# A change to a kernel

A Trainium2 kernel in raw Bass. Each change is traced through the code before it is run; then its result is given, and at the end why.

## The inputs

From the reference program:

~~~python
D_MODEL = 1024
BATCH = 1
SEQ = 512
DEPTH = 2
N_MIXERS = 2
N_GDN_LAYERS = (DEPTH + 1) // 2
N_DIFF_LAYERS = DEPTH // 2
GDN_HEADS = 8
GDN_DK = 128
GDN_DV = 128
GDN_QK = GDN_HEADS * GDN_DK
GDN_V = GDN_HEADS * GDN_DV
GDN_CONV = 4
GDN_CHUNK = 64
GDN_IN = 2 * GDN_QK + 2 * GDN_V + 2 * GDN_HEADS
DIFF_HEADS = 8
DIFF_HD = D_MODEL // (2 * DIFF_HEADS)
DIFF_IN = 3 * D_MODEL
DIFF_Q_BLOCK = 128
ROPE_THETA = 10000.0
FFN_HIDDEN = 2816
FFN_CONV = 3
DEEPNORM_ALPHA = (2.0 * DEPTH) ** 0.25
DEEPNORM_BETA = (8.0 * DEPTH) ** -0.25
LN_EPS = 1e-5
RMS_EPS = 1e-6
kernel_name = "hybrid_gdn_diffattn_convffn_deepnorm"
_drawn_inputs = setup_inputs
def setup_inputs(seed: int = 0) -> dict:
    key = jax.random.key(seed)
    ks = jax.random.split(key, 24)
    f32 = jnp.float32
    nrm = lambda k, shape, s: jax.random.normal(k, shape, f32) * s
    x = jax.random.normal(ks[0], (BATCH, SEQ, D_MODEL), f32)
    offset = jax.random.randint(ks[1], (BATCH, 1), 0, 4096, dtype=jnp.int32)
    positions = offset + jnp.arange(SEQ, dtype=jnp.int32)[None, :]
    ng, nd = N_GDN_LAYERS, N_DIFF_LAYERS
    conv_ch = 2 * GDN_QK + GDN_V
    dt = jnp.exp(jax.random.uniform(ks[2], (ng, GDN_HEADS), f32, math.log(1e-3), math.log(1e-1)))
    return {
        "x": x,
        "positions": positions,
        "gdn_w_in": nrm(ks[3], (ng, D_MODEL, GDN_IN), D_MODEL ** -0.5),
        "gdn_conv_w": nrm(ks[4], (ng, GDN_CONV, conv_ch), GDN_CONV ** -0.5),
        "gdn_a_log": jnp.log(jax.random.uniform(ks[5], (ng, GDN_HEADS), f32, 1.0, 16.0)),
        "gdn_dt_bias": dt + jnp.log(-jnp.expm1(-dt)),
        "gdn_norm_w": 1.0 + nrm(ks[6], (ng, GDN_DV), 0.02),
        "gdn_w_out": nrm(ks[7], (ng, GDN_V, D_MODEL), GDN_V ** -0.5 * DEEPNORM_BETA),
        "diff_w_in": nrm(ks[8], (nd, D_MODEL, DIFF_IN), D_MODEL ** -0.5),
        "diff_lam_q1": nrm(ks[9], (nd, DIFF_HD), 0.1),
        "diff_lam_k1": nrm(ks[10], (nd, DIFF_HD), 0.1),
        "diff_lam_q2": nrm(ks[11], (nd, DIFF_HD), 0.1),
        "diff_lam_k2": nrm(ks[12], (nd, DIFF_HD), 0.1),
        "diff_subln_w": 1.0 + nrm(ks[13], (nd, 2 * DIFF_HD), 0.02),
        "diff_w_out": nrm(ks[14], (nd, D_MODEL, D_MODEL), D_MODEL ** -0.5 * DEEPNORM_BETA),
        "ffn_w_up": nrm(ks[15], (DEPTH, D_MODEL, 2 * FFN_HIDDEN), D_MODEL ** -0.5),
        "ffn_conv_w": nrm(ks[16], (DEPTH, FFN_CONV, 2 * FFN_HIDDEN), FFN_CONV ** -0.5),
        "ffn_conv_b": nrm(ks[17], (DEPTH, 2 * FFN_HIDDEN), 0.01),
        "ffn_w_down": nrm(ks[18], (DEPTH, FFN_HIDDEN, D_MODEL), FFN_HIDDEN ** -0.5 * DEEPNORM_BETA),
        "ln_mix_g": 1.0 + nrm(ks[19], (DEPTH, D_MODEL), 0.02),
        "ln_mix_b": nrm(ks[20], (DEPTH, D_MODEL), 0.01),
        "ln_ffn_g": 1.0 + nrm(ks[21], (DEPTH, D_MODEL), 0.02),
        "ln_ffn_b": nrm(ks[22], (DEPTH, D_MODEL), 0.01),
    }
def setup_inputs(seed=0):
    import zlib
    import numpy as np
    out = dict(_drawn_inputs(seed))
    spreads = {}
    factors = {'gdn_norm_w': 24.165,
     'diff_lam_q1': 34.724,
     'diff_lam_k1': 50.096,
     'diff_lam_k2': 33.04,
     'diff_subln_w': 24.876,
     'ffn_conv_b': 8.0,
     'ln_mix_b': 3.1,
     'ln_ffn_b': 3.054,
     'diff_lam_q2': 8.0}
    for name, (base, spread) in spreads.items():
        noise = np.random.default_rng([zlib.crc32(name.encode()), seed]).standard_normal(out[name].shape)
        drawn = base * np.exp(spread * noise) if base else spread * noise
        out[name] = __import__('jax').numpy.asarray(drawn.astype(out[name].dtype))
    for name, factor in factors.items():
        out[name] = (out[name] * factor).astype(out[name].dtype)
    return out
~~~

## The kernel

This version passes the check below. Parts that the changes do not touch are left out, as marked.

~~~python
from contextlib import ExitStack
import itertools
import math
import numpy as np
import concourse.bass as bass
from concourse import mybir
F32 = mybir.dt.float32
F32R = mybir.dt.float32r
BF16 = mybir.dt.bfloat16
I32 = mybir.dt.int32
ALU = mybir.AluOpType
ACT = mybir.ActivationFunctionType
AX = mybir.AxisListType
ds = bass.ds
P = 128
T = 512
# ... lines 17 to 19 left out
HEADS = 8
# ... lines 21 to 34 left out
WS = 4
BASE = 8
NB = P // BASE
LEVELS = [8, 16, 32, 64]
GDN_AHEAD = HEADS - 1
ATT_AHEAD = HEADS - 2
ATT_FILL = [(1, 0, 0), (7, 0, 1), (8, 0, 2), (9, 0, 3), (10, 1, 0), (11, 1, 1), (12, 1, 2), (13, 1, 3), (14, 0, 4),
            (14, 1, 4), (15, 0, 5), (15, 1, 5)]
HELD = WS
OUT_BANKS = [[(0, 1), (2, 3), (4, 6), (5, 7)], [(0, 1), (2, 3), (4, 5), (6, 7)], [(0, 1), (4, 5), (6, 7), (2, 3)],
             [(0, 1), (2, 3), (4, 5), (6, 7)]]
TURN_BANKS = [OUT_BANKS[1], OUT_BANKS[0], OUT_BANKS[1], OUT_BANKS[2]]
UP_BANKS = [(0, 1, 2, 3), (0, 1, 4, 5)]
POOL_TB = [0, 2, 0, 2]
C_GDN_IN = 0
C_GDN_OUT = C_GDN_IN + 4 * HEADS
C_UP = [C_GDN_OUT + HEADS, 0]
C_DOWN = [C_UP[0] + 2 * JT, 0]
C_V = C_DOWN[0] + JT
C_QK = C_V + KT
C_ATT_OUT = C_QK + 2 * HEADS
C_UP[1] = C_ATT_OUT + HEADS
C_DOWN[1] = C_UP[1] + 2 * JT
CHUNKS = C_DOWN[1] + JT
T_GDN_IN = 0
T_UP = [T_GDN_IN + 4 * HEADS, 0]
T_QK = T_UP[0] + 2 * JT
T_UP[1] = T_QK + 2 * HEADS
# ... lines 63 to 76 stand in the diff
                     "q exp", "k exp", "v silu"])
ID, ID_N = numbered(["q1", "q2", "k1", "k2", "v1", "v2", "q norm", "k norm"])
TWO_PI = 2.0 * math.pi
def two_pi_parts():
    rest, parts = TWO_PI, []
    for bits in (7, 15, 23):
        step = 2.0 ** (2 - bits)
        part = math.floor(rest / step) * step
        parts.append(part)
        rest -= part
    return parts + [float(np.float32(rest))]
ROUND = 1.5 * 2.0 ** 23
def build(nc, a):
    ctx = ExitStack()
    with ctx:
        def sb(name, shape, dt=F32):
            return ctx.enter_context(nc.sbuf_tensor(name, shape, dt))
        def sem(name):
            return ctx.enter_context(nc.semaphore(name))
        x_tok = sb("x_tok", [P, NT, D])
        x_hi = sb("x_hi", [P, KT, T], F32R)
        x_lo = sb("x_lo", [P, KT, T], F32R)
        y_at = nc.sbuf_base
        sb("scratch", [P, KT, T])
        raw = sb("raw", [P, RAW, SLOT])
        w_hi = sb("w_hi", [P, WS, SLOT], F32R)
        w_lo = sb("w_lo", [P, WS, SLOT], F32R)
# ... lines 104 to 111 left out
        after = sb("after", [P, P])
        level = sb("level", [P, len(LEVELS) + 1, P])
        same = sb("same", [P, P])
        place_in = sb("place_in", [P, BASE])
        Lc = sb("Lc", [P, NT, BASE])
# ... lines 117 to 141 left out
        uh_at = y_at + (KT * T + RAW * SLOT + 2 * SLOT * WS) * 4
# ... lines 143 to 164 left out
        PB, ROW, KD, ER, DT, DD, LT, TM, TT, RW, RV, QD = (pair(n, i) for i, n in enumerate(
            ["PB", "ROW", "KD", "ER", "DT", "DD", "LT", "TM", "TT", "RW", "RV", "QD"]))
        WN, AT, LM = ROW, DT, DD
# ... lines 168 to 189 left out
        def chunk_at(c):
            for base, hi, lo in ((C_GDN_OUT, gdn_hi, gdn_lo), (C_ATT_OUT, att_hi, att_lo)):
                if base + WS <= c < base + HEADS:
                    return hi[c - base - WS], lo[c - base - WS]
            return w_hi[:, c % WS, :], w_lo[:, c % WS, :]
        bank = [ctx.enter_context(nc.psum_tensor(f"bank{i}", [P, T], F32)) for i in range(8)]
        def X(e, i):
            return bank[2 + 3 * e + i]
# ... lines 198 to 216 left out
        d_pe, d_dve, d_act, d_pool = sem("d_pe"), sem("d_dve"), sem("d_act"), sem("d_pool")
# ... lines 218 to 224 left out
        def halves(x, s, h):
            return x.rearrange("p (b h j) -> p b h j", h=2, j=s)[:, :, h, :]
# ... lines 227 to 249 left out
        def split_hi(act, base, it, r):
            s = (base + r) % WS
            act.wait_ge(raw_loaded[(base + r) % RAW], 16 * ((base + r) // RAW + WS // RAW * it + 1))
            if not (isinstance(it, int) and base + WS * it + r < WS):
                act.wait_ge(chunk_done, base + WS * it + r - WS + 1)
            nc.scalar.activation(w_hi[:, s, :], raw[:, (base + r) % RAW, :], ACT.Copy).then_inc(hi_ready, 1)
        def split_lo(dve, base, it, r):
            s = (base + r) % WS
            dve.wait_ge(hi_ready, base + WS * it + r + 1)
            nc.vector.tensor_tensor(w_lo[:, s, :], raw[:, (base + r) % RAW, :], w_hi[:, s, :].bitcast(F32),
                                    ALU.subtract).then_inc(lo_ready, 1)
        def hold_hi(act, c, free):
            act.wait_ge(raw_loaded[c % RAW], 16 * (c // RAW + 1))
            act.wait_ge(*free)
            nc.scalar.activation(chunk_at(c)[0][:, :], raw[:, c % RAW, :], ACT.Copy).then_inc(hi_ready, 1)
        def hold_lo(dve, c):
            dve.wait_ge(hi_ready, c + 1)
            hi, lo = chunk_at(c)
            nc.vector.tensor_tensor(lo[:, :], raw[:, c % RAW, :], hi[:, :].bitcast(F32),
# ... lines 269 to 277 left out
        def _(sp):
            def load(base, it, r, src, first=False):
                if not first:
                    sp.wait_ge(lo_ready, base + WS * it + r - RAW + 1)
# ... lines 282 to 284 left out
            def load_gdn(it, r, first=False):
                tile = ORDER[r % 4] * HEADS + r // 4
                load(C_GDN_IN, 2 * it, r, tile_of(w_gdn, (2 * it + tile) * P), first)
# ... lines 288 to 300 left out
            load_gdn(0, 0, first=True)
# ... lines 302 to 306 left out
            load_gdn(0, 1, first=True)
# ... lines 308 to 328 left out
            def load_row(h):
                if h == 0:
                    sp.wait_ge(rows_stored, 16 * NT)
                if h >= 2:
                    sp.wait_ge(d_pe, 1 + (h - 2) * PE_N + PE_AT["v3"])
# ... lines 334 to 341 left out
            for c in range(5, 4 * HEADS + 1):
                if c < 4 * HEADS:
                    load_gdn(c // 8, c % 8)
                else:
                    load_rows(C_GDN_OUT, a["gdn_w_out"][0], 0)
                if c % 4 == 0:
                    load_row(c // 4 - 1)
            for k in range(1, HEADS):
                load_rows(C_GDN_OUT + k, a["gdn_w_out"][0], k)
# ... lines 351 to 383 left out
        def _(pool):
# ... lines 385 to 389 left out
            def select(view, op, fill, base, pattern, cm):
                made(nc.gpsimd.affine_select(out=view, in_=view, compare_op=op, fill=fill, base=base,
# ... lines 392 to 415 left out
            for i, s in enumerate(LEVELS):
# ... lines 417 to 433 left out
            with pool.Fori(0, PAIRS) as it:
                for e in BOTH:
                    h = 2 * it + e
                    from_act = 1 + h * ACT_N
                    pool.wait_ge(d_dve, 1 + h * DVE_N)
                    pool.wait_ge(d_act, from_act + ACT_AT["er"])
# ... lines 440 to 442 left out
                    pool.wait_ge(d_dve, D_DVE0 + h * DVE_N + DVE_AT["A"])
                    nc.gpsimd.tensor_tensor(AT[e][:, :, :], AT[e][:, :, :], rep(upto[:, :]),
                                            ALU.mult).then_inc(d_pool, 1)
            def affine(i):
                for tb in range(POOL_TB[i]):
# ... lines 448 to 453 left out
                    nc.gpsimd.tensor_tensor(y, y, gb[:, 1, :], ALU.add).then_inc(ln_pool, 1)
# ... lines 455 to 474 left out
        def _(act):
            def hi(j, tb):
                for half in range(2):
                    act.wait_ge(turned, stage_x(j, tb, half))
                    nc.scalar.activation(tokens(x_hi, tb, half), turned_bank(j, tb, half), ACT.Copy).then_inc(x_hi_ready, 1)
            act.wait_ge(eps_ready, 1)
            nc.scalar.activation(small[:, 9:10], eps[:, 1:2], ACT.Copy)
            hi(0, 0)
            hi(0, 1)
            split_hi(act, 0, 0, 0)
            hi(0, 2)
            hi(0, 3)
            act.wait_ge(wab_loaded, 16)
            act.wait_ge(wab_zero, 2)
            nc.scalar.activation(wab_hi[:, :, 0:2 * HEADS], w_ab[:, :, :], ACT.Copy).then_inc(wab_act, 1)
# ... lines 490 to 498 left out
            nc.scalar.activation(abT[0:2 * HEADS, :], bank[2][0:2 * HEADS, :], ACT.Copy).then_inc(abT_act, 1)
# ... lines 500 to 515 left out
            nc.scalar.activation(gcol_t[0:NT * HEADS, :], bank[2][0:NT * HEADS, 192:192 + P], ACT.Copy).then_inc(ab_act, 1)
            gate(0, 0)
            act.wait_ge(taps_ready, 1)
            def tap(h, r):
                act.wait_ge(chunk_done, 4 * h + r + 1)
                act.wait_ge(in_act, 1 + IA_N * h + (IA["q silu"] if r == 3 else 0))
                nc.scalar.activation(scr[:, r % 2, :], bank[r % 2][:, :], ACT.Copy,
                                     scale=gcw(3, (r - 1) * 8 + h)).then_inc(in_act, 1)
            def silu(h, e, r):
# ... lines 525 to 527 left out
                if r < 3:
                    act.wait_ge(in_act, 1 + IA_N * h + IA["qk"[r - 1] + " silu"])
                    nc.scalar.activation(sq_qk[r - 1][:, :], dst[:, :], ACT.Square).then_inc(in_act, 1)
            def norm_ln(h, e, i):
                act.wait_ge(in_sums, 2 * h + i + 1)
                nc.scalar.activation(sq_qk[i][:, :], X(e, i)[:, :], ACT.Ln, bias=bias_rms).then_inc(in_act, 1)
            def norm_exp(h, i):
                act.wait_ge(in_act, 1 + IA_N * h + IA["qk"[i] + " ln"])
                nc.scalar.activation(sq_qk[i][:, :], sq_qk[i][:, :], ACT.Exp, scale=-0.5).then_inc(in_act, 1)
            def differences(h, e):
                act.wait_ge(d_dve, 1 + h * DVE_N)
                act.wait_ge(row_loaded[e], 8 * (h - e) + 16)
                for dst, col, sign, key in ((DD, neg_col, 1.0, "DDr"), (DT, gcol, -1.0, "DTr")):
                    for n in range(NT):
                        ins = nc.scalar.activation(dst[e][:, n, :], ROW[e][:, n, :], ACT.Relu,
                                                   bias=col[:, n, ds(h, 1)], scale=sign)
                    ins.then_inc(d_act, 1)
            def decays(h, e):
                for dst, key in ((DD, "DDr"), (DT, "DTr")):
                    act.wait_ge(d_act, 1 + h * ACT_N + ACT_AT[key])
                    nc.scalar.activation(dst[e][:, :, :], dst[e][:, :, :], ACT.Exp, scale=-1.0).then_inc(d_act, 1)
                for n in range(NT):
                    ins = nc.scalar.activation(ER[e][:, n, :], ROW[e][:, n, :], ACT.Exp, bias=gmid[:, n, ds(h, 1)])
                ins.then_inc(d_act, 1)
            def step(h, e, more, first=False):
                def v3(b):
                    return b[:, :].rearrange("p (n t) -> p n t", n=NT)
                def pe(name):
                    act.wait_ge(d_pe, 1 + h * PE_N + PE_AT[name])
                if not first:
                    differences(h, e)
                    decays(h, e)
                if not more:
                    split_hi(act, C_GDN_IN, h, 7)
                silu(h, e, 3)
                pe("lt")
                nc.scalar.activation(LT[e][:, :, :], v3(X(e, 0)), ACT.Copy).then_inc(d_act, 1)
                if more:
                    split_hi(act, C_GDN_IN, h, 7)
                    gate(h + 1, 1 - e)
# ... lines 568 to 580 stand in the diff
                nc.scalar.activation(S_V[e][:, 1, :], X(e, 1)[:, 0:P], ACT.Copy).then_inc(d_act, 1)
                pe("w")
                nc.scalar.activation(WN[e][:, :, :], v3(X(e, 0)), ACT.Copy, scale=-1.0).then_inc(d_act, 1)
                if more:
                    silu(h + 1, 1 - e, 2)
                for n in range(1, NT):
                    pe(f"v{n}")
                    nc.scalar.activation(S_V[e][:, 1, :], X(e, 1)[:, n * P:(n + 1) * P], ACT.Copy).then_inc(d_act, 1)
                    if more and n < 3:
                        norm_ln(h + 1, 1 - e, n - 1)
                pe("o")
                nc.scalar.activation(PB[e][:, :, :].rearrange("p n t -> p (n t)"), X(e, 2)[:, :],
                                     ACT.Square).then_inc(d_act, 1)
                if more:
                    tap(h + 1, 3)
                rms = LT[e][:, :, :].rearrange("p n t -> p (n t)")
                pe("ms")
                nc.scalar.activation(rms, X(e, 0)[:, :], ACT.Ln, bias=bias_rms).then_inc(d_act, 1)
                if more:
                    norm_exp(h + 1, 0)
                    norm_exp(h + 1, 1)
                act.wait_ge(d_act, 1 + h * ACT_N + ACT_AT["ln"])
                nc.scalar.activation(rms, rms, ACT.Exp, scale=-0.5).then_inc(d_act, 1)
            tap(0, 1)
# ... lines 605 to 618 left out
            step(0, 0, True, first=True)
# ... lines 620 to 630 left out
            def mixer_out(l):
# ... lines 632 to 637 left out
                hi(j, 0)
                hi(j, 1)
# ... lines 640 to 643 left out
                hi(j, 2)
                hi(j, 3)
            def split_up(l, r):
# ... lines 647 to 649 left out
                nc.scalar.activation(w_hi[:, c % WS, :], raw[:, c % RAW, :], ACT.Copy).then_inc(hi_ready, 1)
            def down(l):
# ... lines 652 to 664 left out
                if l == 0:
                    hi(j, 0)
                deviation(i, 2)
                if l == 0:
                    hi(j, 1)
# ... lines 670 to 672 left out
                if l == 0:
                    hi(j, 2)
                    hi(j, 3)
            def ffn(l):
                def tiles(it):
                    for r in range(4):
# ... lines 679 to 691 left out
                        else:
                            act.wait_ge(f_dve, 1 + 4 * p + 3)
                            nc.scalar.activation(u_hi[:, ds(2 * it + s, 1), :].rearrange("p a t -> p (a t)"), acc,
                                                 ACT.Copy).then_inc(f_act, 1)
# ... lines 696 to 703 left out
            for tb in range(NT):
                for half in range(2):
                    wait_done(act, ST_V, tb, half)
                    nc.scalar.activation(v_tok[:, tb, half * T:(half + 1) * T], bank[2 * tb + half][:, :],
                                         ACT.Copy).then_inc(v_out, 1)
            act.wait_ge(lam_dve, LAM_DVE)
            def take(g, kind):
# ... lines 711 to 713 left out
                nc.scalar.activation(qk_raw[kind][:, :], bank[kind][:, :], ACT.Copy,
                                     scale=(HD ** -0.5 if kind == 0 else 1.0)).then_inc(bank_read[kind], 1)
            def step(it, r):
                h = 2 * it + r
                more = not (isinstance(h, int) and h == HEADS - 1)
# ... lines 719 to 725 left out
                def turned_p(qb):
                    W = (qb + 1) * P
                    act.wait_ge(t_pe, 1 + h * TP_N + TP["turn", qb])
                    nc.scalar.activation(PTs[qb % 2][:, 0:W], bank[2][:, 0:W], ACT.Copy).then_inc(t_act, 1)
# ... lines 730 to 735 left out
                if not more:
# ... lines 737 to 739 left out
                if more:
                    take(h + 1, 0)
                else:
                    split_hi(act, C_QK, it, 2 * r + 5)
                    hold_hi(act, C_ATT_OUT + 4, (v_head, HEADS))
                exps(3)
                turned_p(2)
                if more:
                    split_hi(act, C_QK, it, 2 * r + 4)
                else:
                    hold_hi(act, C_ATT_OUT + 5, (v_head, HEADS))
                turned_p(3)
                if not more:
                    hold_hi(act, C_ATT_OUT + 6, (rope_head, R_DVE0 + RD_N * h + RD["kr"]))
                    hold_hi(act, C_ATT_OUT + 7, (rope_head, R_DVE0 + RD_N * h + RD["kr"]))
                if more:
# ... lines 756 to 761 left out
            def out_hi(h):
                act.wait_ge(n_pe, h + 1)
                nc.scalar.activation(u_hi[:, ds(h, 1), :].rearrange("p a t -> p (a t)"), bank[3][:, :], ACT.Copy,
# ... lines 765 to 778 left out
        def _(dve):
# ... lines 780 to 782 left out
            for i, s in enumerate([*bank_read, in_act, in_dve, d_pe, d_dve, d_act, d_pool, f_act, f_dve,
                                   t_pe, t_dve, t_act, rope_head]):
                start = D_DVE0 if s is d_dve else R_DVE0 if s is rope_head else 1
                nc.vector.memset(scr[:, 0, i:i + 1], 0.0).then_inc(s, start)
            nc.vector.memset(eps[:, 1:2], LN_EPS).then_inc(eps_ready, 1)
            def lo(j, tb):
# ... lines 789 to 792 left out
            lo(0, 0)
            lo(0, 1)
            split_lo(dve, 0, 0, 0)
            lo(0, 2)
            lo(0, 3)
# ... lines 798 to 803 left out
            nc.vector.tensor_reduce(place_in[:, :], ident[:, :].rearrange("p (b j) -> p j b", j=BASE), AX.X,
                                    ALU.add).then_inc(place_ready, 1)
# ... lines 806 to 813 left out
            nc.vector.tensor_tensor(a_in, a_in, row, ALU.add).then_inc(ab_dve, 1)
# ... lines 815 to 818 left out
            nc.vector.tensor_scalar(ab[:, 1, :, HEADS:], ab[:, 1, :, HEADS:], 1.0, F32_MAX, ALU.add,
# ... lines 820 to 823 left out
            nc.vector.tensor_tensor(a_in, a_in, z, ALU.add).then_inc(ab_dve, 1)
# ... lines 825 to 835 left out
            def tap(h, r, j):
# ... lines 837 to 842 left out
                ins = nc.vector.scalar_tensor_tensor(acc[:, sh:T], bank[r % 2][:, 0:T - sh], gcw(3 - sh, i * 8 + h),
                                                     acc[:, sh:T], ALU.mult, ALU.add)
                ins.then_inc(in_dve if j < 2 else bank_read[r % 2], 1)
            def norms(h, e):
                for i, name in enumerate("qk"):
# ... lines 848 to 851 left out
            def spread(e):
                return TT[e][:, 0:2, :].rearrange("p a (b m j) -> p (a b) m j", m=BASE, j=BASE)
            def solve(h, e):
                def own(name):
                    dve.wait_ge(d_dve, D_DVE0 + h * DVE_N + DVE_AT[name])
                rows_of = X(1 - e, 2)[:, 0:NT * BASE * BASE].rearrange("p (n m j) -> p n m j", m=BASE, j=BASE)
                dve.wait_ge(d_pe, 1 + h * PE_N + PE_AT["bc"])
                nc.vector.scalar_tensor_tensor(Tc[:, :, :], rows_of[:, :, BASE - 1, :], place_in[:, BASE - 1:BASE],
                                               place_in[:, :].unsqueeze(1).to_broadcast([P, NT, BASE]), ALU.mult,
                                               ALU.add).then_inc(d_dve, 1)
                before = "c0"
                for m in range(BASE - 2, 0, -1):
                    own(before)
                    nc.vector.tensor_tensor(step_c[:, :, 0:m], rows_of[:, :, m, 0:m],
                                            Tc[:, :, m:m + 1].to_broadcast([P, NT, m]), ALU.mult).then_inc(d_dve, 1)
                    own(f"c{m}")
                    nc.vector.tensor_tensor(Tc[:, :, 0:m], Tc[:, :, 0:m], step_c[:, :, 0:m], ALU.add).then_inc(d_dve, 1)
                    before = f"a{m}"
            def step(h, e, more):
                def pe(name):
                    dve.wait_ge(d_pe, 1 + h * PE_N + PE_AT[name])
                def own(name):
                    dve.wait_ge(d_dve, D_DVE0 + h * DVE_N + DVE_AT[name])
                def act(name):
                    dve.wait_ge(d_act, 1 + h * ACT_N + ACT_AT[name])
                def v3(b):
                    return b[:, :].rearrange("p (n t) -> p n t", n=NT)
                def rep(mask):
                    return mask.unsqueeze(1).to_broadcast([P, NT, P])
                def bc(t):
                    return t[:, :, ds(h, 1)].to_broadcast([P, NT, P])
                def masked(i):
                    pe(f"P{LEVELS[i]}")
                    nc.vector.tensor_tensor(PB[e][:, :, :], v3(X(e, 0)), rep(level[:, i + 1, :]),
                                            ALU.mult).then_inc(d_dve, 1)
                def added(i):
                    s = LEVELS[i]
                    if i < len(LEVELS) - 1:
# ... lines 890 to 898 stand in the diff
                own("L")
                nc.vector.tensor_tensor(TM[e][:, :, :], LM[e][:, :, :], rep(level[:, 0, :]), ALU.mult).then_inc(d_dve, 1)
                own("Lb")
                nc.vector.tensor_reduce(Lc[:, :, :], TM[e][:, :, :].rearrange("p n (b j) -> p n j b", j=BASE), AX.X,
                                        ALU.add).then_inc(d_dve, 1)
                own("Lc")
# ... lines 905 to 913 stand in the diff
                own(SOLVE[-1])
                nc.vector.tensor_tensor(TM[e][:, :, :].rearrange("p n (b j) -> p n b j", j=BASE),
# ... lines 916 to 921 stand in the diff
                nc.vector.tensor_tensor(KD[e][:, :, :], v3(X(e, 2)), bc(kdecs), ALU.mult).then_inc(d_dve, 1)
                if more:
                    split_lo(dve, C_GDN_IN, h, 7)
                    tap(h + 1, 1, 0)
                added(0)
                pe("vt")
                nc.vector.tensor_tensor(RV[e][:, :, :], v3(X(1 - e, 2)), bc(beta), ALU.mult).then_inc(d_dve, 1)
                if not more:
                    hold_lo(dve, C_GDN_OUT + 4)
                masked(1)
                if more:
                    tap(h + 1, 1, 1)
                added(1)
                if more:
                    tap(h + 1, 1, 2)
                else:
                    hold_lo(dve, C_GDN_OUT + 5)
                masked(2)
                if more:
                    split_lo(dve, C_GDN_IN, h, 8)
                else:
                    hold_lo(dve, C_GDN_OUT + 6)
                added(2)
                if more:
# ... lines 946 to 948 left out
                if not more:
                    hold_lo(dve, C_GDN_OUT + 7)
                if more:
                    for j in range(3):
                        tap(h + 1, 2, j)
                for n in range(NT - 1):
                    pe(f"S{n}")
                    S, new = S_V[e][:, 0, :], X(e, 0)[:, n * P:(n + 1) * P]
                    if n == 0:
                        nc.vector.tensor_copy(S, new).then_inc(d_dve, 1)
                        if more:
                            split_lo(dve, C_GDN_IN, h, 10)
                    else:
                        own(f"S{n - 1}")
                        nc.vector.scalar_tensor_tensor(S, S, ER[e][:, n, P - 1:P], new, ALU.mult,
                                                       ALU.add).then_inc(d_dve, 1)
                if more:
# ... lines 966 to 968 left out
                out, slot = TM[e][:, :, :].rearrange("p n t -> p (n t)"), ds(h, 1)
                u = u_hi[:, slot, :].rearrange("p a t -> p (a t)")
                dve.wait_ge(d_act, 1 + h * ACT_N + ACT_AT["rms"])
                nc.vector.tensor_tensor(TM[e][:, :, :], v3(X(e, 2)), LT[e][:, :, :], ALU.mult).then_inc(d_dve, 1)
                own("o1")
                nc.vector.scalar_tensor_tensor(out, out, gdn_nw, gT[e][:, :], ALU.mult, ALU.mult).then_inc(d_dve, 1)
                own("og")
                nc.vector.tensor_copy(u, out).then_inc(d_dve, 1)
                own("hi")
                nc.vector.tensor_tensor(u_lo[:, slot, :].rearrange("p a t -> p (a t)"), out, u.bitcast(F32),
                                        ALU.subtract).then_inc(d_dve, 1)
# ... lines 980 to 1001 left out
            def stats(i, tb):
                def own(*key):
                    dve.wait_ge(ln_dve, LN[i, *key])
                for half in range(2):
# ... lines 1006 to 1008 left out
                    nc.vector.scalar_tensor_tensor(z, z, ALPHA, psum, ALU.mult,
                                                   ALU.add).then_inc(ln_dve, 1)
# ... lines 1011 to 1016 left out
            def scaled(i, tb):
# ... lines 1018 to 1028 left out
                for half in range(2):
                    c = slice(half * T, (half + 1) * T)
                    nc.vector.scalar_tensor_tensor(y[:, c], y[:, c], rstd, gb[:, 1, c], ALU.mult,
                                                   ALU.add).then_inc(ln_dve, 1)
            def split(c):
                split_lo(dve, c, 0, 0)
            def mixer_out(l):
# ... lines 1036 to 1041 left out
                lo(j, 0)
                split(C_UP[l] + 1)
                lo(j, 1)
# ... lines 1045 to 1050 left out
                lo(j, 2)
                lo(j, 3)
            def table(t, shift, k):
                dve.wait_ge(rope_dve, k)
                nc.vector.tensor_scalar(turns[:, :], ang[:, :], 1.0 / TWO_PI, shift, ALU.mult, ALU.add).then_inc(rope_dve, 1)
                dve.wait_ge(rope_dve, k + 1)
                nc.vector.tensor_scalar(turns[:, :], turns[:, :], ROUND, ROUND, ALU.add, ALU.subtract).then_inc(rope_dve, 1)
                src = ang
                for i, part in enumerate(two_pi_parts()):
                    dve.wait_ge(rope_dve, k + 2 + i)
                    nc.vector.scalar_tensor_tensor(t[:, :], turns[:, :], -part, src[:, :], ALU.mult,
                                                   ALU.add).then_inc(rope_dve, 1)
                    src = t
                dve.wait_ge(rope_dve, k + 6)
                nc.vector.tensor_scalar(t[:, :], t[:, :], shift * TWO_PI, 3.1415925, ALU.add, ALU.min).then_inc(rope_dve, 1)
# ... lines 1066 to 1072 left out
            def lambda_sums():
# ... lines 1074 to 1078 left out
                nc.vector.tensor_reduce(small[:, 0:2], lamp[:, :, :], AX.X, ALU.add).then_inc(lam_dve, 1)
            def lambda_rest():
# ... lines 1081 to 1083 left out
                nc.vector.tensor_scalar(neg_lam, small[:, 6:7], -LAM_INIT, None, ALU.add).then_inc(lam_dve, 1)
                dve.wait_ge(vec_ready, 4)
                nc.vector.tensor_scalar(att_w, att_nw, (1.0 - LAM_INIT) * SMALL, None, ALU.mult).then_inc(lam_dve, 1)
            def down(l):
# ... lines 1088 to 1103 left out
                if l == 0:
                    lo(j, 0)
                stats(i, 2)
                scaled(i, 2)
                if l == 0:
                    lo(j, 1)
# ... lines 1110 to 1115 left out
                if l == 0:
                    lo(j, 2)
                    lo(j, 3)
            def ffn(l):
                def tiles(it):
                    for r in range(4):
# ... lines 1122 to 1130 left out
                        nc.vector.scalar_tensor_tensor(acc[:, 1:T], b[:, 0:T - 1], fcw(l, 1, t),
                                                       acc[:, 1:T], ALU.mult, ALU.add).then_inc(f_dve, 1)
                        dve.wait_ge(f_dve, 1 + n0 + 1)
                        nc.vector.scalar_tensor_tensor(acc[:, 2:T], b[:, 0:T - 2], fcw(l, 0, t),
                                                       acc[:, 2:T], ALU.mult,
                                                       ALU.add).then_inc(bank_read[r % 2], 1)
# ... lines 1137 to 1155 left out
            def rope(g, kind):
                name = "qk"[kind]
# ... lines 1158 to 1163 left out
                nc.vector.tensor_tensor(dst[:, :], rope1[kind][:, :], rope2[kind][:, :], ALU.add).then_inc(rope_head, 1)
# ... lines 1165 to 1178 left out
            def out_lo(h):
                slot = ds(h, 1)
                dve.wait_ge(n_act, NA_N * h + NA["hi"])
# ... lines 1182 to 1184 left out
            def step(it, r):
                h = 2 * it + r
                first = isinstance(h, int) and h == 0
                more = not (isinstance(h, int) and h == HEADS - 1)
                def own(*key):
                    dve.wait_ge(t_dve, 1 + h * TD_N + TD[key])
                def maxima(qb):
                    for c in range(2):
                        dve.wait_ge(t_pe, 1 + h * TP_N + TP["sc", qb, c])
                        nc.vector.tensor_reduce(att_col[:, qb % 2, 0, c:c + 1],
                                                bank[4 + 2 * (qb % 2) + c][:, 0:(qb + 1) * P], AX.X,
                                                ALU.max, negate=True).then_inc(t_dve, 1)
                def mix(qb):
# ... lines 1198 to 1204 left out
                    nc.vector.scalar_tensor_tensor(Pm[qb % 2][:, 0:W], e0, col[:, 2, 0:1], e1, ALU.mult,
                                                   ALU.add).then_inc(t_dve, 1)
                rope(h, 1)
                if not first:
                    row_factor(h - 1)
                maxima(0)
                if not first:
# ... lines 1212 to 1214 left out
                if not first:
# ... lines 1216 to 1219 left out
                if not more:
# ... lines 1221 to 1224 left out
                if not more:
                    hold_lo(dve, C_ATT_OUT + 4)
                mix(3)
                if more:
# ... lines 1229 to 1235 left out
                if not more:
                    hold_lo(dve, C_ATT_OUT + 6)
                dve.wait_ge(n_act, NA_N * h + NA["sq"])
                nc.vector.tensor_reduce(att_rms[:, 0, :], att_sq[:, :].rearrange("p (n d) -> p n d", n=NT), AX.X,
                                        ALU.add).then_inc(n_dve, 1)
# ... lines 1241 to 1254 left out
        def _(pe):
            def turn(j, tb):
# ... lines 1257 to 1263 left out
            for tb in range(NT):
                pe.wait_ge(x_loaded[tb], 16)
                turn(0, tb)
            def tile(base, it, it_tile, r, t):
                pe.wait_ge(lo_ready, base + WS * it + r + 1)
                pe.wait_ge(bank_read[t % 2], it_tile + 1)
                s = (base + r) % WS
                for k in range(KT):
                    block_products(t % 2, s, k, k == KT - 1)
            def unit(i, tb, k, c, K, hi, lo, held, done):
                pe.wait_ge(lo_ready, c + 1)
                tok, (high, low) = slice(tb * P, (tb + 1) * P), chunk_at(c)
                for half in range(2):
                    out, cols = bank[OUT_BANKS[i][tb][half]][:, :], slice(half * T, (half + 1) * T)
                    nc.tensor.matmul(out, hi[:, k, tok], high[:, cols], start=(k == 0), stop=False)
                    nc.tensor.matmul(out, hi[:, k, tok], low[:, cols], start=False, stop=False)
                    ins = nc.tensor.matmul(out, lo[:, k, tok], high[:, cols], start=False, stop=(k == K - 1))
# ... lines 1281 to 1284 left out
            def block_products(b, s, k, last, cols=slice(0, T)):
                hi, lo = (w[:, s, k * P:(k + 1) * P] for w in (w_hi, w_lo))
                out = bank[b][:, cols]
                nc.tensor.matmul(out, hi, x_hi[:, k, cols], start=(k == 0), stop=False)
                nc.tensor.matmul(out, hi, x_lo[:, k, cols], start=False, stop=False)
                ins = nc.tensor.matmul(out, lo, x_hi[:, k, cols], start=False, stop=last)
# ... lines 1291 to 1299 left out
            def square_sum(h, e, i):
                pe.wait_ge(in_act, 1 + IA_N * h + IA["qk"[i] + " sq"])
                nc.tensor.matmul(X(e, i)[:, :], ones[:, :], sq_qk[i][:, :], start=True, stop=True).then_inc(in_sums, 1)
            def mixer_unit(l, tb, k):
                unit(2 * l, tb, k, (C_GDN_OUT, C_ATT_OUT)[l] + k, HEADS, u_hi, u_lo, tb == NT - 1, k == HEADS - 1)
            def step(h, e, more):
                def dve(name):
                    pe.wait_ge(d_dve, D_DVE0 + h * DVE_N + DVE_AT[name])
                def act(name):
                    pe.wait_ge(d_act, 1 + h * ACT_N + ACT_AT[name])
                def pool(name):
                    pe.wait_ge(d_pool, 1 + h * POOL_N + POOL_AT[name])
                def fill(p0, p1):
                    if more:
                        project(h + 1, p0, p1)
                    else:
                        for q in range(p0 * 2 * GDN_AHEAD // (4 * KT), p1 * 2 * GDN_AHEAD // (4 * KT)):
                            if q == 0:
                                pe.wait_ge(bank_read[0], T_UP[0] // 2 + 1)
                                pe.wait_ge(bank_read[1], T_UP[0] // 2 + 1)
                            if q == 1:
                                pe.wait_ge(d_act, 1 + (HEADS - 2) * ACT_N + ACT_AT["ln"])
                            if q == 2 * GDN_AHEAD - 2:
                                pe.wait_ge(d_dve, D_DVE0 + h * DVE_N)
                            mixer_unit(0, q % 2, q // 2)
                def four(i, lhsT, rhs, turn=False):
                    for n in range(NT):
                        out = X(e, i)[:, n * P:(n + 1) * P]
                        if turn:
                            ins = nc.tensor.transpose(out, lhsT(n), ident[:, :])
                        else:
                            ins = nc.tensor.matmul(out, lhsT(n), rhs(n), start=True, stop=True)
                    ins.then_inc(d_pe, 1)
                def part(i, lhsT, rhs, s, h):
                    for n in range(NT):
                        c = slice(n * P, (n + 1) * P)
                        ins = nc.tensor.matmul(halves(X(e, i)[:, c], s, h), lhsT[e][:, n, :], halves(rhs[e][:, n, :], s, h),
                                               start=True, stop=True)
                    ins.then_inc(d_pe, 1)
                def at(t):
                    return lambda n: t[e][:, n, :]
                def cols(t):
                    return lambda n: t[e][:, n * P:(n + 1) * P]
                pe.wait_ge(d_dve, 1 + h * DVE_N)
                fill(0, 7)
                pe.wait_ge(in_dve, 1 + ID_N * h + ID["k norm"])
                four(0, cols(kT), cols(kT))
                four(1, cols(kT), cols(qT))
                four(2, cols(kT), None, turn=True)
                fill(7, 9)
                dve("L")
                four(0, at(LM), None, turn=True)
                fill(9, 11)
                dve("R")
                nc.tensor.matmul(X(1 - e, 2)[:, 0:NT * BASE * BASE], same[:, :], TT[e][:, 0:2, :].rearrange("p a b -> p (a b)"),
                                 start=True, stop=True).then_inc(d_pe, 1)
                fill(11, 16)
                p = 16
                for i, s in enumerate(LEVELS):
                    if i == 0:
                        act("LT")
                        dve("T0")
                    else:
# ... lines 1363 to 1368 stand in the diff
                        pe.wait_ge(in_act, 1 + IA_N * h + IA["v silu"])
                        for n in range(NT):
# ... lines 1371 to 1389 stand in the diff
                S, V = S_V[e][:, 0, :], S_V[e][:, 1, :]
                for n in range(NT):
                    c = slice(n * P, (n + 1) * P)
                    ins = nc.tensor.matmul(X(e, 1)[:, c], TT[e][:, n, :], RV[e][:, n, :], start=True, stop=(n == 0))
                    if n > 0:
                        dve(f"S{n - 1}")
                        ins = nc.tensor.matmul(X(e, 1)[:, c], WN[e][:, n, :], S, start=False, stop=True)
                    ins.then_inc(d_pe, 1)
                    if n == 0:
                        four(0, at(RW), at(TT))
                        fill(p, p + 1)
                        p += 1
                        act("w")
                        pool("mA")
                    else:
                        fill(p, p + 1)
                        p += 1
                        nc.tensor.matmul(X(e, 2)[:, c], S, QD[e][:, n, :], start=True, stop=False)
                    act(f"v{n}")
                    if n < NT - 1:
                        nc.tensor.matmul(X(e, 0)[:, c], KD[e][:, n, :], V, start=True, stop=True)
                    nc.tensor.matmul(X(e, 2)[:, c], V, AT[e][:, n, :], start=(n == 0), stop=True).then_inc(d_pe, 1)
                    if n == 1:
                        fill(p, p + 1)
                        p += 1
                        if more:
                            square_sum(h + 1, 1 - e, 1)
                fill(p, p + 1)
                assert p + 1 == 4 * KT
                act("sq")
                nc.tensor.matmul(X(e, 0)[:, :], mean_h[:, :], PB[e][:, :, :].rearrange("p n t -> p (n t)"),
# ... lines 1421 to 1474 left out
            def up_tile(l, r, cols):
# ... lines 1476 to 1478 left out
                for k in range(KT):
                    if k % 4 == 0:
                        pe.wait_ge(x_split, stage_x(2 * l + 1, (cols.stop - 1) // P, k // 4))
                    block_products(UP_BANKS[l][r], (C_UP[l] + r) % WS, k, k == KT - 1, cols)
            def turn_out(i, tb):
# ... lines 1484 to 1487 left out
                turn(i + 1, tb)
# ... lines 1489 to 1530 left out
            pe.wait_ge(d_dve, D_DVE0 + HEADS * DVE_N)
# ... lines 1532 to 1549 left out
            def project_qk(g, odd, p0, p1):
                for p in range(p0, p1):
# ... lines 1552 to 1555 left out
                    block_products(kind, (C_QK + 2 * odd + kind) % WS, k, k == KT - 1)
# ... lines 1557 to 1566 left out
            def step(it, r):
                h = 2 * it + r
                last = isinstance(h, int) and h == HEADS - 1
                def dve(*key):
                    pe.wait_ge(t_dve, 1 + h * TD_N + TD[key])
                def act(*key):
                    pe.wait_ge(t_act, 1 + h * TA_N + TA[key])
                def fill(p0, p1):
                    if last:
                        for q in range(len(ATT_FILL)):
                            if p0 <= ATT_FILL[q][0] < p1:
                                if q == 0:
                                    pe.wait_ge(bank_read[0], T_UP[1] // 2 + 1)
                                    pe.wait_ge(bank_read[1], T_UP[1] // 2 + 1)
                                if ATT_FILL[q][1:] == (1, 0):
                                    act("exp", 2, 1)
                                mixer_unit(1, *ATT_FILL[q][1:])
                    else:
                        project_qk(h + 1, (r + 1) % 2, p0, p1)
# ... lines 1586 to 1596 left out
                def turn(qb):
# ... lines 1598 to 1611 left out
                first = isinstance(h, int) and h == 0
                fill(0, 1)
                rotate(h, 1)
                fill(1, 3)
# ... lines 1616 to 1618 left out
                fill(3, 4)
                if not first:
                    turned_out(h - 1)
                fill(4, 5)
                turn(0)
                scores(2)
                pe.wait_ge(v_head, h + 1)
                if not first:
                    pe.wait_ge(n_dve, ND_N * (h - 1) + ND["lo"])
                values(0)
                fill(5, 7)
                turn(1)
                scores(3)
                values(1)
                fill(7, 11)
                turn(2)
                fill(11, 13)
# ... lines 1636 to 1638 left out
                turn(3)
                fill(13, 15)
                values(3)
                fill(15, 16)
# ... lines 1643 to 1666 left out
TA, TA_N = numbered([("exp", 0, 0), ("exp", 0, 1), ("PT", 0), ("exp", 1, 0), ("exp", 1, 1), ("PT", 1), ("exp", 2, 0), ("exp", 2, 1),
# ... lines 1668 to 1672 left out
TD, TD_N = numbered([*highest(0), *mixed(0), *highest(1), *mixed(1), *highest(2), *highest(3), *mixed(2), *mixed(3)])
TP, TP_N = numbered([("sc", 0, 0), ("sc", 0, 1), ("sc", 1, 0), ("sc", 1, 1), ("turn", 0), ("sc", 2, 0), ("sc", 2, 1),
                     ("turn", 1), ("sc", 3, 0), ("sc", 3, 1), ("turn", 2), ("turn", 3), "pv"])
RD, RD_N = numbered(["rope2 q", "qr", "rope2 k", "kr"])
ND, ND_N = numbered(["oc", "ms", "inv", "flag", "o", "lo"])
NA, NA_N = numbered(["sq", "std", "hi"])
D_DVE0 = 1 + DVE_N
# ... lines 1680 to 1682 left out
N_MASKS = 2 + 1 + 2 + 2 + 4 + 1 + 3 + 3 + 1 + 3 * len(LEVELS) + 2 + 2 + 3
AB_DVE = 12
def finished():
    last = [C_GDN_OUT + HEADS - 1, C_DOWN[0] + JT - 1, C_V + KT - 1, C_ATT_OUT + HEADS - 1, C_DOWN[1] + JT - 1]
    at, n = {}, 0
    for stage, tb, half in itertools.product(range(5), range(NT), range(2)):
        if half == 1 and tb == NT - 1:
            at[stage, tb, half] = "chunk", last[stage] + 1
        else:
            n += 1
            at[stage, tb, half] = "half", n
    return at
DONE = finished()
ST_OUT, ST_V = [0, 1, 3, 4], 2
def norm_steps(i):
# ... lines 1698 to 1704 left out
    return [(i, *key) for part in parts for key in part]
LN, _ = numbered([key for i in range(2 * DEPTH) for key in norm_steps(i)])
LN_START = list(itertools.accumulate([0] + [len(norm_steps(i)) for i in range(2 * DEPTH)]))
LP, _ = numbered([(i, key, tb) for i in range(2 * DEPTH) for tb in range(POOL_TB[i]) for key in ("g", "b")])
# ... lines 1709 to 1727 left out
~~~

## The check

Each version is built for the chip and then run in the instruction-level simulator with its race detector on. The run must end, and the outputs must be finite and agree with the reference within bounds. A version can fail by a data race, a semaphore race, a deadlock, NaN or inf, wrong values, a read of memory that it has not written, or a refusal by the build. The simulator fills memory that was never written with NaN and refuses most reads of bytes that still belong to an earlier tile.

## Change 1, to the kernel above

~~~diff
--- before.py
+++ after.py
@@ -63,14 +63,17 @@
 BOTH = (0, 1)
 def numbered(keys):
     return {k: i + 1 for i, k in enumerate(keys)}, len(keys)
-def levels(first, then=()):
-    return [f"P{LEVELS[0]}", *first, f"T{LEVELS[0]}", f"TT{LEVELS[0]}", *then] + [
-        f"{k}{s}" for s in LEVELS[1:] for k in ("P", "T", "TT") if (k, s) != ("T", LEVELS[-1])]
+def levels(first=(), then=(), inside=()):
+    keys = []
+    for s in LEVELS:
+        keys += [f"P{s}", *(first if s == LEVELS[0] else [f"{k}{s}" for k in inside])]
+        keys += [f"T{s}" if s != LEVELS[-1] else f"TT{s}", *(then if s == LEVELS[0] else ())]
+    return keys
 SOLVE = ["c0"] + [f"{k}{m}" for m in range(BASE - 2, 0, -1) for k in "ca"]
-PE_AT, PE_N = numbered(["kk", "qk", "kt", "lt", "bc"] + levels(["tt", "vt"])
+PE_AT, PE_N = numbered(["kk", "qk", "kt", "lt", "bc"] + levels(["tt", "vt"], inside=("tt",))
                        + ["v0", "w", "S0", "v1", "S1", "v2", "S2", "v3", "o", "ms"])
-DVE_AT, DVE_N = numbered(["L", "Lb", "Lc", "R", "A", *SOLVE, "T0", "Rw"] + levels(["kd"], ["Rv"]) + ["S0", "S1", "S2", "o1", "og", "hi", "lo"])
-ACT_AT, ACT_N = numbered(["DDr", "DTr", "DD", "DT", "er", "LT", "TT", "v0", "w", "v1", "v2", "v3", "sq", "ln", "rms"])
+DVE_AT, DVE_N = numbered(["L", "Lb", "Lc", "R", *SOLVE, "T0", "A", "Rw"] + levels(["kd"], ["Rv"]) + ["S0", "S1", "S2", "o1", "og", "hi", "lo"])
+ACT_AT, ACT_N = numbered(["DDr", "DTr", "DD", "DT", "er", "LT", *[f"TT{s}" for s in LEVELS], "v0", "w", "v1", "v2", "v3", "sq", "ln", "rms"])
 POOL_AT, POOL_N = numbered(["qd", "mA"])
 ORDER = (3, 0, 1, 2)
 IA, IA_N = numbered(["q tap", "q silu", "q sq", "k tap", "k silu", "k sq", "q ln", "k ln", "v tap",
@@ -568,13 +571,26 @@
                     tap(h + 1, 1)
                 pe("tt")
                 nc.scalar.activation(TT[e][:, :, :], v3(X(e, 1)), ACT.Copy).then_inc(d_act, 1)
+                def copied(s):
+                    pe(f"tt{s}")
+                    nc.scalar.activation(TT[e][:, :, :], v3(X(e, 2)), ACT.Copy).then_inc(d_act, 1)
                 if not more:
-                    for k in range(WS, HEADS):
-                        hold_hi(act, C_GDN_OUT + k, (d_dve, D_DVE0 + h * DVE_N))
+                    hold_hi(act, C_GDN_OUT + WS, (d_dve, D_DVE0 + h * DVE_N))
+                copied(LEVELS[1])
+                if not more:
+                    hold_hi(act, C_GDN_OUT + WS + 1, (d_dve, D_DVE0 + h * DVE_N))
                 if more:
                     silu(h + 1, 1 - e, 1)
                     split_hi(act, C_GDN_IN, h, 8)
+                copied(LEVELS[2])
+                if more:
                     split_hi(act, C_GDN_IN, h, 9)
+                else:
+                    hold_hi(act, C_GDN_OUT + WS + 2, (d_dve, D_DVE0 + h * DVE_N))
+                copied(LEVELS[3])
+                if not more:
+                    hold_hi(act, C_GDN_OUT + WS + 3, (d_dve, D_DVE0 + h * DVE_N))
+                if more:
                     tap(h + 1, 2)
                     split_hi(act, C_GDN_IN, h, 10)
                 pe("v0")
@@ -890,9 +906,11 @@
                         pe(f"T{s}")
                         old = halves(TM[e][:, :, :].rearrange("p n t -> p (n t)"), s, 0)
                         nc.vector.tensor_tensor(old, halves(X(e, 1)[:, :], s, 0), old, ALU.add).then_inc(d_dve, 1)
-                    pe(f"TT{s}")
-                    old = halves(TT[e][:, :, :].rearrange("p n t -> p (n t)"), s, 1)
-                    nc.vector.tensor_tensor(old, halves(X(e, 2)[:, :], s, 1), old, ALU.add).then_inc(d_dve, 1)
+                    else:
+                        pe(f"TT{s}")
+                        act(f"TT{s}")
+                        old = halves(TT[e][:, :, :].rearrange("p n t -> p (n t)"), s, 1)
+                        nc.vector.tensor_tensor(old, halves(X(e, 2)[:, :], s, 1), old, ALU.add).then_inc(d_dve, 1)
                 pe("kk")
                 act("DD")
                 nc.vector.tensor_tensor(LM[e][:, :, :], v3(X(e, 0)), DD[e][:, :, :], ALU.mult).then_inc(d_dve, 1)
@@ -905,9 +923,6 @@
                 nc.vector.tensor_tensor(spread(e), Lc[:, :, :].unsqueeze(2).to_broadcast([P, NT, BASE, BASE]),
                                         place_in[:, :].unsqueeze(1).unsqueeze(3).to_broadcast([P, NT, BASE, BASE]),
                                         ALU.mult).then_inc(d_dve, 1)
-                pe("qk")
-                act("DT")
-                nc.vector.tensor_tensor(AT[e][:, :, :], v3(X(e, 1)), DT[e][:, :, :], ALU.mult).then_inc(d_dve, 1)
                 if not more:
                     split_lo(dve, C_GDN_IN, h, 7)
                 solve(h, e)
@@ -916,6 +931,9 @@
                                         Tc[:, :, :].unsqueeze(2).to_broadcast([P, NT, NB, BASE]),
                                         same[:, :].rearrange("p (b j) -> p b j", j=BASE).unsqueeze(1).to_broadcast(
                                             [P, NT, NB, BASE]), ALU.mult).then_inc(d_dve, 1)
+                pe("qk")
+                act("DT")
+                nc.vector.tensor_tensor(AT[e][:, :, :], v3(X(e, 1)), DT[e][:, :, :], ALU.mult).then_inc(d_dve, 1)
                 pe("kt")
                 nc.vector.tensor_tensor(RW[e][:, :, :], v3(X(e, 2)), bc(bege), ALU.mult).then_inc(d_dve, 1)
                 masked(0)
@@ -1363,6 +1381,7 @@
                         dve(f"T{LEVELS[i - 1]}")
                     four(0, at(LT), at(TM))
                     if i == 0:
+                        dve("A")
                         four(1, at(TM), None, turn=True)
                         fill(p, p + 1)
                         p += 1
@@ -1371,19 +1390,25 @@
                             ins = nc.tensor.transpose(X(1 - e, 2)[:, n * P:(n + 1) * P], vT[e][:, n * P:(n + 1) * P],
                                                       ident[:, :])
                         ins.then_inc(d_pe, 1)
-                    fill(p, p + 2)
-                    p += 2
-                    if i == 0:
+                        fill(p, p + 1)
+                        p += 1
                         dve("kd")
-                        act("TT")
                     else:
+                        four(2, at(TM), None, turn=True)
+                        fill(p, p + 1)
+                        p += 1
                         dve(f"P{s}")
-                        dve(f"TT{LEVELS[i - 1]}")
+                    act(f"TT{s}")
                     if s != LEVELS[-1]:
                         part(1, TT, PB, s, 0)
-                    part(2, PB, TT, s, 1)
+                        fill(p, p + 1)
+                        p += 1
+                    else:
+                        part(2, PB, TT, s, 1)
                     if more and s == LEVELS[2]:
                         square_sum(h + 1, 1 - e, 0)
+                fill(p, p + 1)
+                p += 1
                 fill(p, p + 1)
                 p += 1
                 dve(f"TT{LEVELS[-1]}")
~~~

### Trace

1. The diff, hunk by hunk.
 - Lines 63-76: `levels` is rewritten. `PE_AT` gains `tt16`, `tt32`, `tt64` and loses `TT8`-`TT32`. `DVE_AT` moves `A` behind `T0` and loses `TT8`-`TT32`. In `ACT_AT`, `TT` becomes `TT8`, `TT16`, `TT32`, `TT64`.
 - ACT step: `copied(s)` copies X(e,2) into `TT[e]`. The four `hold_hi` calls and the splits are interleaved with it.
 - DVE `added`: the `TT` addition is kept only at level 64, with a new `act` wait.
 - DVE step: the `A` product moves from before `solve` to after `T0`.
 - PE step: `dve("A")` is added, `four(2, at(TM), None, turn=True)` comes in at levels 16-64, `part(2)` stays only at 64, and the fills move.

2. Key order against emission.
 - PE gives P8, tt, vt, T8; P16, tt16, T16; P32, tt32, T32; P64, tt64, TT64. In the code, `four(0)` comes first, then the transpose, `vt` at level 8, and last `part`. This matches.
 - DVE gives L, Lb, Lc, R, c0..a1, T0, A, Rw, P8, kd, T8, Rv, P16, T16, P32, T32, P64, TT64. The moved product stands after the T0 product and before `RW`, and `added(0)` now increments once, before `Rv`. This matches as far as printed; the calls for level 64 fall in lines 946-948, left out.
 - ACT gives LT, TT8, TT16, TT32, TT64, v0; the copies come in that order. `D_DVE0 = 1 + DVE_N` and the start memset follow the new count.
 - `SOLVE[-1]` is `a1`, still the last solve instruction. Pool waits on `DVE_AT["A"]` by name, so its mask still follows the product.

3. Does moving `A` leave qk exposed in X(e,1)? The `tt` transpose overwrites X(e,1). `dve("T0")` used to cover the read and no longer does, but `dve("A")` stands directly before `four(1, at(TM), None, turn=True)`. The product keeps `pe("qk")` and `act("DT")`. `AT` is `DT` in place, and PE reads `AT` only after `pool("mA")`.

4. Level 8 on PE. `vt` goes to X(1-e,2), whose `bc` rows were last read inside `solve`, before T0. `dve("kd")` follows P8 on DVE, so `PB` is ready. `act("TT8")` means that the ACT copy out of X(e,1) has ended, so `part(1, TT, PB, 8, 0)` may overwrite X(e,1).

5. X(e,2) as transpose target.
 - Level 16: it held kt, read by kd; PE waited for `T8`, which is behind kd.
 - Level 32: it held tt16, read by ACT; PE passed `act("TT16")` in the level before.
 - Level 64: likewise through `act("TT32")`. `part(2, PB, TT, 64, 1)` follows `act("TT64")`.
 - Output `o`: the first write is after `dve("TT64")`, the DVE read of that bank.
 While ACT reads the bank, PE only fills banks 0 and 1 (or mixer banks 0-3; for h = 7, e = 1, X(1,2) is bank 7). No PSUM bank collision follows.

6. Can `copied(16)` overwrite `TT` while PE still reads it as stationary operand? The reader is `part(1)` of level 8, ahead of `tt16` on PE. The Trainium skill's TensorE page says that matmuls start and end in program order, so `pe("tt16")` covers the read. Levels 32 and 64 repeat this. DVE's only later `TT` write has `act("TT64")` and `pe("TT64")` in front; `four(0, at(RW), at(TT))` follows `dve("TT64")`.

7. `TM` is read by the tt16 transpose and written by `added(1)`, which waits for `pe("T16")`, later on PE. After tt64 the next write of `TM` is `o1`, far behind. No race.

8. Are the values the same? `part(1)` forms TM·PB on the half-0 columns, and the old `part(2)` formed its transpose on the half-1 columns. With `TM` updated by T8, its transpose is the old updated `TT`. At 64, `TT` holds the transpose after T32 and only the half-1 part is added. `TM` after 64 was never formed in the old code either (no T64 key). The halves agree.

9. Fill count. Start 16; level 8 uses 16, 17, 18; level 16 uses 19, 20; level 32 uses 21, 22; level 64 uses 23; after the loop 24, 25. So p = 26. The n loop adds 1 + 2 + 1 + 1 = 5, giving 31, and `assert p + 1 == 4 * KT` holds with 32.

10. Deadlock in the last head, where hold chunks feed fills. `q` runs to p1·14//32. Chunk k = 4 (q = 8) enters at fill(20, 21), k = 5 (q = 10) at fill(25, 26), k = 6 (q = 12) at fill(29, 30).
 - k = 4: ACT holds it right after TT8, DVE lowers it after Rv, before `masked(1)`. PE needs it after T16 has issued. Closed.
 - k = 5: hi after `copied(16)`, which needs tt16, issued before fill(19, 20) (q below 8). DVE lowers it after `added(1)`. Closed.
 - k = 6: DVE's `hold_lo` stands before `added(2)` and needs hi after `copied(32)`; tt32 follows P32 with no wait between. Closed.
 - k = 7: hi after `copied(64)`; its lo stands behind lines 946-948, and no fill of this step uses k = 7.

11. Deadlock with `more`. ACT runs `copied(16)`, `silu(h+1, .., 1)`, split 8, `copied(32)`, split 9, `copied(64)`, tap 2, split 10.
 - `silu`, if it waits for DVE's tap(1, 2) (its lines are left out), needs DVE past `added(1)`, which needs T16 and so TT16, already copied. Closed.
 - DVE's `split_lo` 8 before `added(2)` needs split 8, ahead of `copied(32)`; its `chunk_done` of 4h+5 was met long before. Closed.
 - tap 2 and split 10 need chunk_done 4h+7. If `project` spends KT = 8 units per tile (its body is left out), that is unit 23, and fill(23, 24) stands before PE's `act("TT64")`; ACT's `copied(64)` is ahead of tap 2. Closed.
 - `square_sum(h + 1, 1 - e, 0)` at 32 needs "q sq", on ACT before split 8. Closed.

12. `hold_hi` keeps its free condition, `D_DVE0 + h * DVE_N`, the end of the previous head on DVE, and `hi_ready` still rises in chunk order 36..39. The new operands are legal: ACT reads PSUM fp32 and writes SBUF; the transpose takes SBUF `TM` and `ident` into PSUM.

13. Weighing. No printed line gives a fault. The riskiest new access is the ACT overwrite of `TT[e]` from X(e,2) at levels 16-64, closed by `pe(f"tt{s}")` behind the earlier `part(1)` and by `act(f"TT{s}")` before the next use. The remaining doubt is the unseen lines for level 64 on DVE and `project`. The forecast is a pass.

Verdict before the run: it passes the check (chance of passing: 91 in 100).

### Result

The version passed the check. It also gave the right result on a Trainium2 chip.

## Why change 1 passed

A near version deadlocked:

~~~text
DeadlockException: Deadlock detected!
simulate(): machine quiescent with 46 timeline(s) still parked — deadlock:
  core 0 I-1444: parked on SemWait { wait: SyncWait { sync_type: semaphore, id: 101, ant_name: Some("raw_loaded1"), wait_mode: sem_ge_imm, wait_value: Some(320), wait_reg: None }, receive_overhead_ns: 4 }
  core 0 I-259: parked on SemWait { wait: SyncWait { sync_type: semaphore, id: 103, ant_name: Some("lo_ready"), wait_mode: sem_ge_imm, wait_value: Some(38), wait_reg: None }, receive_overhead_ns: 0 }
[cut]
~~~

From that version to this one:

~~~diff
--- before.py
+++ after.py
@@ -576,7 +576,8 @@
                     nc.scalar.activation(TT[e][:, :, :], v3(X(e, 2)), ACT.Copy).then_inc(d_act, 1)
                 if not more:
-                    for k in range(WS, HEADS):
-                        hold_hi(act, C_GDN_OUT + k, (d_dve, D_DVE0 + h * DVE_N))
+                    hold_hi(act, C_GDN_OUT + WS, (d_dve, D_DVE0 + h * DVE_N))
                 copied(LEVELS[1])
+                if not more:
+                    hold_hi(act, C_GDN_OUT + WS + 1, (d_dve, D_DVE0 + h * DVE_N))
                 if more:
                     silu(h + 1, 1 - e, 1)
@@ -585,5 +586,9 @@
                 if more:
                     split_hi(act, C_GDN_IN, h, 9)
+                else:
+                    hold_hi(act, C_GDN_OUT + WS + 2, (d_dve, D_DVE0 + h * DVE_N))
                 copied(LEVELS[3])
+                if not more:
+                    hold_hi(act, C_GDN_OUT + WS + 3, (d_dve, D_DVE0 + h * DVE_N))
                 if more:
                     tap(h + 1, 2)
~~~

The place most likely to break was the last head's prefetch on the in-order ACT queue. `hold_hi` for chunk c waits for `raw_loaded[c % RAW]` to reach `16 * (c // RAW + 1)`, and `load` waits for `lo_ready` at `base + WS * it + r - RAW + 1`.

The near version ran four `hold_hi` calls, chunks 36 to 39, before `copied(LEVELS[1])`. Its message fits chunk 39 with RAW = 2 (deduced; that line is left out): `raw_loaded1` at 16 * (39 // 2 + 1) = 320, and the load of 39 waiting for `lo_ready` 39 - 2 + 1 = 38. The message gives no engine names; I-1444 is likely that ACT hold, I-259 likely the SP load.

`lo_ready` 38 comes from `hold_lo(dve, C_GDN_OUT + 5)`, which stands after `added(1)`. That needs T16, which PE issues only after `act("TT16")`, and ACT gives TT16 in the `copied` call behind the parked hold: a cycle.

In the passing version chunk 36 is held before `copied(LEVELS[1])`, 37 after it, 38 after `copied(LEVELS[2])`, 39 after `copied(LEVELS[3])`. Chunk 39's hold thus follows `copied(LEVELS[1])`, the copy that frees DVE to reach the lowering of 37 that its load needs; the loads of 36 to 38 need none of the `copied` calls. The deciding rule, that a queue parked on a wait runs nothing behind it, is supported by the Trainium skill's PSUM page: the ScalarE queue is strict FIFO.

The trace in hindsight. The forecast was right. Step 10 decided it: it follows the placement of each hold against the copies. Its fill numbers recount correctly (q = 8, 10, 12 at fills 20, 25, 29).

Step 10 has a gap: it treats chunks 36 to 39 without the `raw_loaded` wait in `hold_hi` and the `lo_ready` wait in `load`, the link on which the near version stopped. Recounted with RAW = 2, loads of 36, 37, 38 and 39 need `lo_ready` 35, 36, 37 and 38, all reachable in the new order.

Steps 2, 11 and 13 rested partly on left-out lines: level 64 on DVE, the body of `project`, and the waits of `silu`. The pass settles those doubts for the simulator; the separate chip result was also right.

To carry over. When a copy that another engine waits for is put on an in-order queue behind buffer-fill instructions, follow each fill's wait through the loader to the instruction that frees its slot, and check that this instruction does not itself need the copy.
